# A change to a kernel

A Trainium2 kernel in raw Bass. Each change is traced through the code before it is run; then its result is given, and at the end why.

## The inputs

From the reference program:

~~~python
D_MODEL = 1024
BATCH = 1
SEQ = 1024
DEPTH = 1
N_META = 16
EPS = 1e-6
N_BRANCH = 4
POOL_WINDOWS = (2, 4, 8, 16)
POOL_GROUP = 64
POOL_W = POOL_GROUP * 4
MLA_HEADS = 8
QK_NOPE = 64
QK_ROPE = 32
V_DIM = 64
Q_RANK = 256
KV_RANK = 128
ROPE_THETA = 10000.0
MLA_W = MLA_HEADS * V_DIM
Q_BLOCK = 128
CONF_W = 256
CONF_K = 31
SC_W = 256
SC_K = 3
IN_SPLITS = (POOL_W, POOL_W,
             Q_RANK, KV_RANK, QK_ROPE, MLA_W,
             2 * CONF_W, CONF_W,
             3 * SC_W, SC_W,
             N_BRANCH * D_MODEL)
IN_W = sum(IN_SPLITS)
N_MEM = 256
D_MIX = D_MODEL
ML_HEADS = 4
ML_DH = D_MIX // 2 // ML_HEADS
ML_W = ML_HEADS * ML_DH
ML_CHUNK = 64
CONV_W = 4
FX_HEADS = 8
FX_DH = (D_MIX - ML_W) // FX_HEADS
FX_W = FX_HEADS * FX_DH
X_HEADS = 4
X_DH = D_MODEL // X_HEADS
D_FF = 4 * D_MODEL
IN_SIZES = (2 * ML_W, ML_W, ML_W, ML_HEADS, ML_HEADS, FX_W, FX_W, FX_W, FX_HEADS)
IN_COLS = 4 * ML_W + 2 * ML_HEADS + 3 * FX_W + FX_HEADS
def setup_inputs(seed=0):
    out = dict(first_inputs(seed))
    for name, value in second_inputs(seed + 1).items():
        if name != "x":
            out[name + "_2"] = value
    return out
def setup_inputs(seed=0):
    import zlib
    import numpy as np
    out = dict(_drawn_inputs(seed))
    spreads = {}
    factors = {'gate_bias': 8.0,
     'q_norm_g': 8.0,
     'kv_norm_g': 8.0,
     'conf_dw_b': 4.3,
     'conf_ln_g': 2.965,
     'conf_ln_b': 7.571,
     'ml_conv_b_2': 8.0,
     'ml_b_i_2': 64.0,
     'ml_b_f_2': 42.072,
     'fx_b_f_2': 34.928,
     'ln_x_2': 6.886,
     'ln_mem_2': 4.911}
    for name, (base, spread) in spreads.items():
        noise = np.random.default_rng([zlib.crc32(name.encode()), seed]).standard_normal(out[name].shape)
        drawn = base * np.exp(spread * noise) if base else spread * noise
        out[name] = __import__('jax').numpy.asarray(drawn.astype(out[name].dtype))
    for name, factor in factors.items():
        out[name] = (out[name] * factor).astype(out[name].dtype)
    return out
~~~

## The kernel

This version passes the check below. Parts that the changes do not touch are left out, as marked.

~~~python
from contextlib import ExitStack, contextmanager
import numpy as np
import concourse.bass as bass
from concourse import mybir
F32 = mybir.dt.float32
F32R = mybir.dt.float32r
ALU = mybir.AluOpType
ACT = mybir.ActivationFunctionType
AX = mybir.AxisListType
ds = bass.ds
P = 128
D = 1024
KT = D // P
S = 1024
ST = S // P
META = 16
L = META + S
A_PITCH = S + 64
HB = 512
# ... lines 20 to 58 left out
GROWS = ("pre", "post", "ln1", "lnx", "lnmem", "ln2", "lnf")
HEADS = 8
MLA_ORDER, MLA_BANKS = (0, 1, 7, 6, 5, 2, 4, 3), (4, 3, 0, 3, 0, 2, 3, 0)
FX_J = (3, 0, 2, 1)
FX_FIRST = (0, 4, 5, 8)
# ... lines 64 to 70 stand in the diff
def ffn_pair(u):
    return (2 + u) % 4
class Steps:
# ... lines 74 to 82 left out
        self.bank = banks
# ... lines 84 to 96 left out
TILES = (4, 5, 6, 7, 0, 1, 2, 3)
HALVES = {"w_o": 0, "ml_v": 2, "fx_v": 3, "w_out": 4, "w_xo": 6, "ffn": 8}
# ... lines 99 to 107 left out
        n0 = self.n
# ... lines 109 to 112 left out
def block_kernel(nc, x_d, meta_d, units_d, vecs_d, grows_d, consts_d, rope_d, poolw_d, mem_d, out_d):
# ... lines 114 to 117 left out
    memh_d = nc.dram_tensor("mem_hi_rows", [P, KT, 256], F32, kind="Internal").ap()
    meml_d = nc.dram_tensor("mem_lo_rows", [P, KT, 256], F32, kind="Internal").ap()
# ... lines 120 to 124 left out
    with ctx:
# ... lines 126 to 130 left out
        a_base = -(-nc.sbuf_base // 256) * 256
        A_hi = sb("A_hi", [P, KT, A_PITCH], F32R)[:, :, A_PITCH - L:A_PITCH]
        A_lo = sb("A_lo", [P, KT, A_PITCH], F32R)[:, :, A_PITCH - L:A_PITCH]
        w_raw = sb("w_raw", [P, 2, 1024])
        w_hi = sb("w_hi", [P, 2, 1024], F32R)
        w_lo = sb("w_lo", [P, 2, 1024], F32R)
        consts = sb("consts", [P, 4, P])
        ident, neg_future, neg_past, ones = (consts[:, j, :] for j in range(4))
# ... lines 139 to 148 left out
        def at(name, base, offset, shape, dt=F32):
# ... lines 150 to 153 left out
        def ar(name, offset, shape, dt=F32):
            return at(name, arena_base, offset, shape, dt)
        def xr(name, offset, shape, dt=F32):
# ... lines 157 to 160 left out
        X = xr("X", 0, [P, ST, D])
# ... lines 162 to 206 left out
        pv = ar("pv", 0, [P, 2, L])
# ... lines 208 to 218 left out
        rows = {nm: ar(f"row_{nm}", 16512 + 4096 * j, [P, S]) for j, nm in
# ... lines 220 to 226 left out
        ml_sq = ar("ml_sq", 61632, [P, ST, P])
        dmask = ar("dmask", 65728, [P, 2, P])
        conv = ar("conv", 66752, [P, 2, S])
# ... lines 230 to 242 stand in the diff
        x_p = ar("x_p", 24576, [P, 4, 256])
        x_pT = ar("x_pT", 28672, [P, 2, S])
# ... lines 245 to 252 stand in the diff
        U_hi = ar("U_hi", 0, [P, KT, S], F32R)
        U_lo = ar("U_lo", 32768, [P, KT, S], F32R)
        relu = ar("relu", 65536, [P, 2, S])
# ... lines 256 to 267 stand in the diff
        def pair(k):
            return ps[:, 2 * k:2 * k + 2, :]
        def quad(k):
# ... lines 271 to 274 left out
        w_hi_ready, w_lo_ready, unit_done = sem("w_hi_ready"), sem("w_lo_ready"), sem("unit_done")
# ... lines 276 to 280 left out
        s_norm = {k: sem(f"norm_{k}") for k in ("g", "std", "xn", "tr", "hi", "lo")}
        NORM = {"pre": (0, 0), "ln1": (9, 16), "lnmem": (17, 32), "lnx": (19, 48), "ln2": (27, 64)}
        STD = {"pre": 0, "ln1": 9, "lnmem": 17, "lnx": 19, "ln2": 27}
        NORM_END = {"pre": 9, "ln1": 17, "lnmem": 19, "lnx": 27, "ln2": 35}
# ... lines 285 to 287 left out
        def asems(tag, more):
            return {k: sem(f"{tag}_{k}") for k in ("projA", "aux", "qk", "negmax", "p", "t", "pt", "pv", "o", "oT", "res",
                                                   "out") + more}
        s_mla = asems("mla", ("proj", "projV", "hi"))
        fx = {k: sem(f"fx_{k}") for k in ("half", "q_hi", "q_lo", "dup0", "dup1", "sc", "nm", "p", "t", "ph", "pl", "vh", "vl", "pv",
                                          "o", "inv", "inv_out", "inv_in", "out", "ones")}
        mem_moved = sem("mem_moved")
        cz, cln_f, cln_m, cln_sq, cln_col, cln_std, cln_diag, cln_bc, cln_n, cln_s, cln_f2, cln_hi, cln_lo = (
            sem(f"conf_{k}") for k in ("z", "conv", "mean", "sq", "col", "std", "diag", "bc", "norm", "silu", "prod", "hi", "lo"))
# ... lines 297 to 305 left out
        sw = {k: sem(f"sweep_{k}") for k in ("ml_v", "fx_v", "w_out", "w_xo", "ffn")}
# ... lines 307 to 313 left out
        ff = {k: sem(f"ff_{k}") for k in ("relu", "sq", "hi", "lo")}
# ... lines 315 to 317 left out
        def _(sp):
            def load(n, slot, width, landed_from=None, n_static=None):
                sp.dma_start(w_raw[:, slot, 0:width], units_d[ds(n, 1), :, 0:width].rearrange("a p c -> (a p) c")
                             if not isinstance(n, int) else units_d[n, :, 0:width]).then_inc(w_landed[slot], 16)
            def fx_loads():
                n0 = FIRST["fx_heads"]
                def copies(m):
# ... lines 325 to 327 left out
                    sp.wait_ge(fx["q_hi"], 2 * m + 1)
                    sp.dma_start(fx_qb[0:64, e, cols].bitcast(F32), fx_qa[0:64, e, cols].bitcast(F32)).then_inc(landed, 16)
                    sp.wait_ge(fx["q_hi"], 2 * m + 2)
                    sp.dma_start(fx_ka[0:64, e, cols].bitcast(F32), fx_ka[64:128, e, cols].bitcast(F32)).then_inc(landed, 16)
# ... lines 332 to 350 stand in the diff
                sp.wait_ge(s_norm["lo"], NORM_END["lnmem"])
# ... lines 352 to 382 stand in the diff
                    fx_loads()
                elif name == "x_k":
                    continue
                elif name == "w_out":
                    for n in range(n0 + 2, n0 + 8):
                        sp.wait_ge(w_lo_ready, n - 1)
                        load(n, n % 2, 1024)
                elif iterations == 1:
                    for u, width in enumerate(widths):
                        if n0 + u >= 2:
                            sp.wait_ge(w_lo_ready, n0 + u - 1)
                        load(n0 + u, (n0 + u) % 2, width)
                else:
                    with sp.Fori(0, iterations) as i:
                        for u, width in enumerate(widths):
                            sp.wait_ge(w_lo_ready, i * len(widths) + (n0 + u - 1))
                            load(i * len(widths) + (n0 + u), (n0 + u) % 2, width)
            for o, t in enumerate(TILES):
                sp.wait_ge(lf_out, o + 1)
                sp.dma_start(out_t[:, t, :], lnf_t[1][:, o % 2, :]).then_inc(lf_st[o % 2], 16)
            sp.wait_ge(lf_st[0], 16 * ST // 2)
            sp.wait_ge(lf_st[1], 16 * ST // 2)
        @block.gpsimd
        def _(pool):
            def low(n, slot):
                pool.wait_ge(w_hi_ready, n + 1)
                nc.gpsimd.tensor_tensor(w_lo[:, slot, :], w_raw[:, slot, :], w_hi[:, slot, :].bitcast(F32),
                                        ALU.subtract).then_inc(w_lo_ready, 1)
            def lows(a, b):
                if a % 2:
                    low(a, 1)
                    a += 1
                with pool.Fori(0, (b - a) // 2) as i:
                    low(i * 2 + a, 0)
# ... lines 417 to 424 stand in the diff
            def new_x(o):
                t = TILES[o]
                pool.wait_ge(y_new, o + 1)
# ... lines 428 to 438 stand in the diff
            def value_low(h):
                i, c, e = h // 2, 64 * (h % 2), h % 2
                pool.wait_ge(fx["vh"], h + 1)
                nc.gpsimd.tensor_tensor(fx_vs[:, e, :, 64 - c:128 - c], fx_vraw[:, i, :, c:c + 64],
                                        fx_vs[:, e, :, c:c + 64].bitcast(F32), ALU.subtract).then_inc(fx["vl"], 1)
            def normalised(h, lows_done):
                rows = slice(64 * (h % 2), 64 * (h % 2) + 64)
# ... lines 446 to 479 stand in the diff
        def _(pe):
            def passes(outs, slot, off, kts, m, hi, lo, step=P, first=True, final=True):
                last = None
                for j, k in enumerate(kts):
                    o = off + j * step
                    for q, (w, v) in enumerate(((w_hi, hi), (w_hi, lo), (w_lo, hi))):
                        for out, cols in outs:
                            last = nc.tensor.matmul(out, w[:, slot, o:o + m], v[:, k, cols] if k is not None else v[:, cols],
                                                    start=(first and j == 0 and q == 0),
                                                    stop=(final and j == len(kts) - 1 and q == 2))
                return last
            def halves(k, rows=slice(0, P), off=META):
                return [(ps[rows, 2 * k, :], slice(off, off + HB)), (ps[rows, 2 * k + 1, :], slice(off + HB, off + S))]
            def unit(n, slot, k):
                pe.wait_ge(w_lo_ready, n + 1)
                passes(halves(k), slot, 0, range(KT), P, A_hi, A_lo).then_inc(unit_done, 1)
            def unit_meta(n, slot, k):
                pe.wait_ge(w_lo_ready, n + 1)
                q = L // 4
                passes([(ps[:, 4 * k + c, 0:q], slice(c * q, (c + 1) * q)) for c in range(4)], slot, 0, range(KT), P,
                       A_hi, A_lo).then_inc(unit_done, 1)
# ... lines 501 to 519 left out
            def lead_in(c0, n0, units, pairs=(0, 1), half=1):
                cols = slice(META + half * HB, META + (half + 1) * HB)
                def work(o):
# ... lines 523 to 525 left out
                    for u in range(units):
                        if o == 4:
                            pe.wait_ge(w_lo_ready, n0 + u + 1)
# ... lines 529 to 533 left out
            def lead_out(name, n0, units, pairs=(0, 1), half=0):
                pe.wait_ge(s_norm["lo"], NORM_END[name])
                for u in range(units):
                    passes(halves(pairs[u])[half:half + 1], (n0 + u) % 2, 0, range(KT), P, A_hi, A_lo).then_inc(unit_done, 1)
            def sweep_unit(n, slot, kp, hi, lo, off, tiles=TILES, free=None, signal=True, bank=0):
                pe.wait_ge(w_lo_ready, n + 1)
                last = None
                for o, t in enumerate(tiles):
                    if kp == 0 and free is not None:
                        free(o)
                    tok = slice(off + t * P, off + (t + 1) * P)
                    for j in range(2):
                        k = 2 * kp + j
                        for q, (v, w) in enumerate(((hi, w_hi), (hi, w_lo), (lo, w_hi))):
                            last = nc.tensor.matmul(ps[:, bank + t, :], v[:, k, tok], w[:, slot, j * HB:(j + 1) * HB],
                                                    start=(k == 0 and q == 0), stop=(k == KT - 1 and q == 2))
# ... lines 550 to 557 stand in the diff
                    for kp, (wh, wl, slot) in enumerate(held):
                        if o == 0:
                            pe.wait_ge(w_lo_ready, n + kp + 1)
                        for j in range(2):
                            k = 2 * kp + j
                            for q, (v, w) in enumerate(((hi, wh), (hi, wl), (lo, wh))):
                                last = nc.tensor.matmul(ps[:, t, :], v[:, k, tok], w[:, slot, j * HB:(j + 1) * HB],
                                                        start=(k == 0 and q == 0), stop=(k == KT - 1 and q == 2))
                        if o + 1 == ST:
                            last.then_inc(unit_done, 1)
                    if o + 1 < ST:
                        last.then_inc(bank_done, 1)
                    if then is not None:
                        then(o)
# ... lines 572 to 576 left out
            last.then_inc(s_norm["tr"], 1)
            n0 = FIRST["mla_in"]
            lead = lead_in(1, n0, 2, (2, 3), half=0)
            for t in range(ST):
# ... lines 581 to 583 left out
                transposes(lambda j: pre_t[1][:, (t + 1) % 2, j * P:(j + 1) * P],
                           lambda j: ps[:, 2 * (t % 2) + j // 4, (j % 4) * P:(j % 4 + 1) * P], KT).then_inc(s_norm["tr"], 1)
# ... lines 586 to 817 left out
            def sweep(name, split, hi, lo, off, evac, tiles=TILES, free=None):
                n0 = FIRST[name]
                sweep_half(name, split, hi, lo, off, tiles, free)
                for kp in range(4):
                    sweep_unit(n0 + 4 + kp, (n0 + kp) % 2, kp, hi, lo, off,
                               free=lambda o: pe.wait_ge(evac, tiles.index(TILES[o]) + 1))
# ... lines 824 to 904 left out
            for kp in range(4):
                sweep_unit(n0 + kp, (n0 + kp) % 2, kp, A_hi, A_lo, META, tiles=range(ST),
                           free=lambda o: pe.wait_ge(ml["osig"], 4) if o == 4 else
                           pe.wait_ge(ml["out"], 5) if o == 6 else None)
            n0 = FIRST["fx_heads"]
            def fx_half(m, bank, lo, hi):
                u, hb = m // 2, m % 2
                if lo == 0:
                    pe.wait_ge(w_lo_ready, n0 + u + 1)
# ... lines 914 to 916 left out
                for x in range(lo, hi):
                    k, q = x // 3, x % 3
                    w, v = ((w_hi, A_hi), (w_hi, A_lo), (w_lo, A_hi))[q]
                    last = nc.tensor.matmul(ps[:, bank, :], w[:, (n0 + u) % 2, k * P:(k + 1) * P], v[:, k, cols],
                                            start=(x == 0), stop=(x == 23))
                if hi == 24:
                    last.then_inc(*((fx["half"], 1) if hb == 0 else (unit_done, 1)))
# ... lines 924 to 930 stand in the diff
                    bank, at_ = FX_BANK[j][ab]
                    qs = slice((2 * j + ab) * P, (2 * j + ab + 1) * P)
                    for c in range(0, 256 * (j + 1), HB):
                        w = min(HB, 256 * (j + 1) - c)
                        out = ps[:, bank + c // HB, at_:at_ + w]
                        nc.tensor.matmul(out, fx_qa[:, e, qs], fx_ka[:, e, c:c + w], start=True, stop=False)
                        if c <= qs.start < c + w:
                            nc.tensor.matmul(ps[:, bank + c // HB, at_ + qs.start - c:at_ + qs.stop - c], fx_ident[:, :], fx_future[:, :],
# ... lines 939 to 954 left out
            def fx_values(h, s):
                k, e, j = 4 * h + s, h % 2, FX_J[s]
                pe.wait_ge(fx["pl"], FX_CHUNKS * h + FX_FIRST[s] + j + 1)
                if s == 0:
                    pe.wait_ge(fx["vl"], h + 1)
# ... lines 960 to 972 left out
                last.then_inc(fx["pv"], 1)
            def mem_tile(o):
                norm_tile("lnmem", mem_t_[1], o, 2 + o, lambda o: pe.wait_ge(sw["fx_v"], 2 * o + 6))
            def fx_fill(piece):
                if piece <= FX_FILL:
                    fx_half(3 + piece // 2, 7, 12 * (piece % 2), 12 * (piece % 2) + 12)
                else:
                    q = piece - FX_FILL - 1
                    n = FIRST["x_k"] + q
                    pe.wait_ge(w_lo_ready, n + 1)
                    if q == 0:
                        pe.wait_ge(fx["q_lo"], 4 * HEADS)
# ... lines 985 to 991 stand in the diff
            mem_tile(1)
            fx_half(1, 1, 0, 24)
            pe.wait_ge(s_norm["lo"], NORM_END["lnmem"])
# ... lines 995 to 997 left out
            for h in range(HEADS):
# ... lines 999 to 1013 left out
            fx_fill(4 * HEADS + 1)
            def fx_read(o):
                if o == 4:
                    pe.wait_ge(fx["pl"], FX_CHUNKS * HEADS)
                if o == 6:
                    pe.wait_ge(fx["o"], 4 * HEADS)
                if o == 7:
                    pe.wait_ge(xa["k"], KT)
            sweep_half("w_out", "mix", A_hi, A_lo, META, range(ST), fx_read)
            def lnx_tile(o):
                banks_read = {0: ST + 2, 1: ST + 4, 4: ST + 6}.get(o)
# ... lines 1025 to 1031 stand in the diff
            for hb in range(2):
# ... lines 1033 to 1041 stand in the diff
                pe.wait_ge(xa["vh"], i + 1)
                for dt in range(2):
                    if not last:
# ... lines 1045 to 1050 left out
            def xhead(i, first):
                if first:
                    pe.wait_ge(w_lo_ready, n0 + 1)
                    pe.wait_ge(s_norm["lo"], NORM_END["lnx"] - 1)
                    passes(halves(3)[1:2], n0 % 2, 0, range(KT), P, A_hi, A_lo)
                    pe.wait_ge(s_norm["lo"], NORM_END["lnx"])
                    passes(halves(3)[0:1], n0 % 2, 0, range(KT), P, A_hi, A_lo).then_inc(unit_done, 1)
# ... lines 1058 to 1090 left out
            sweep_half("w_xo", "xo", A_hi, A_lo, META, range(ST), lambda o: pe.wait_ge(xa["out"], 8) if o == 4 else None)
            n0 = FIRST["ffn"]
            ln2_lead = lead_in(NORM["ln2"][0], n0, 2, (2, 3))
            def ln2_tile(o):
                banks_read = {0: ST + 2, 1: ST + 4, 4: ST + 6, 5: ST + 8}.get(o)
                norm_tile("ln2", ln2_t[1], o, LN2_PAIRS[o], (lambda o: pe.wait_ge(sw["w_xo"], banks_read)) if banks_read else None)
            sweep_tiles(n0 - 4, wxo_hi, wxo_lo, A_hi, A_lo, META, lambda o: pe.wait_ge(sw["w_xo"], TILES[o] + 1),
# ... lines 1098 to 1103 left out
            def ffn_group(i, u0):
                n = i * 16 + n0
                for u in range(u0, 8):
                    if u0 == 0 and u < 4:
                        pe.wait_ge(sw["ffn"], i * 16 + (2 * u + 2))
                    if u >= 4:
                        pe.wait_ge(ff["relu"], i * 8 + (u - 3))
                    unit(n + u, (n0 + u) % 2, ffn_pair(u))
                for kp in range(4):
                    pe.wait_ge(ff["lo"], i * 8 + (2 * kp + 3))
# ... lines 1114 to 1120 stand in the diff
                                   free=lambda o: pe.wait_ge(sw["ffn"], i * 16 + (8 + o + 1)))
            ffn_group(0, 2)
            with pe.Fori(1, 3) as i:
# ... lines 1124 to 1126 left out
        def _(act):
            chain = Chain(act, act_chain)
            fn = nc.scalar.activation
# ... lines 1130 to 1143 stand in the diff
            def settle():
                act.sem_inc(settled, 1)
            def after(n_first, i, per, u):
                n = n_first + u
                if isinstance(i, int):
                    n += i * per
                    if n + 2 < UNITS:
                        act.wait_ge(unit_done, n + 1)
                        feed(n + 2, n % 2, (n + 2) // 2)
                else:
                    act.wait_ge(unit_done, i * per + (n + 1))
                    feed(i * per + (n + 2), n % 2, i * (per // 2) + (n + 2) // 2)
            def bank_ready(half, o, unit):
                if o + 1 < ST:
                    act.wait_ge(bank_done, 7 * half + o + 1)
                else:
                    act.wait_ge(unit_done, unit + 1)
            def done(n_first, i, per, u):
                act.wait_ge(unit_done, i * per + (n_first + u + 1))
            class Norm:
# ... lines 1164 to 1175 left out
                def high(self, o):
                    t = self.order[o]
                    act.wait_ge(s_norm["tr"], NORM[self.name][0] + o + 1)
                    fn(self.hi[:, :, self.off + t * P:self.off + (t + 1) * P],
                       pair(self.pairs[o % len(self.pairs)]).rearrange("p a (b c) -> p (a b) c", c=P), ACT.Copy)\
                        .then_inc(s_norm["hi"], 1)
# ... lines 1182 to 1372 left out
            def split_hi(src, ready, tiles=range(KT)):
                for k in tiles:
                    ready(k)
                    fn(A_hi[:, k, META:L], src[:, k, :], ACT.Copy).then_inc(sp_hi, 1)
# ... lines 1377 to 1384 left out
            def take_y(hb, o, t):
# ... lines 1386 to 1388 left out
                fn(Y[:, t, hb * HB:(hb + 1) * HB], ps[:, t, :], ACT.Identity).then_inc(y_cp, 1)
                if hb:
                    fn(stat[:, 24 + t:25 + t], stat[:, c:c + 1], ACT.Sqrt, scale=1.0 / D, bias=stat[:, 16 + t:17 + t])\
# ... lines 1392 to 1414 stand in the diff
            n0 = FIRST["ml_if"]
            done(n0, 0, 1, 0)
            act.wait_ge(r_f, 1)
            chain(fn(rows["u"][ML_F_ROW:ML_F_ROW + 4, :], ps[0:4, 0:2, :], ACT.Identity, bias=vec("b_i", rows=slice(0, 4))))
            act.sem_inc(r_f, 1)
            after(n0, 0, 1, 0)
            act.wait_ge(r_f, 3)
            hi64 = slice(64, 128)
            chain(fn(rows["e"][hi64, :], rows["f"][hi64, :], ACT.Abs))
            chain(fn(rows["e"][hi64, :], rows["e"][hi64, :], ACT.Exp, scale=-1.0))
            chain(fn(rows["e"][hi64, :], rows["e"][hi64, :], ACT.Ln, bias=1.0))
            act.sem_inc(r_ln, 1)
            act.wait_ge(s_norm["lo"], NORM_END["ln1"])
# ... lines 1428 to 1432 left out
            act.dma_start(negm_d, rows["t"][ML_F_ROW:ML_F_ROW + 4, :]).then_inc(rows_out, 16)
            f8 = slice(FX_F_ROW, FX_F_ROW + 8)
            for e, (c_row, minus) in enumerate((("f", "e"), ("lf", "t"))):
                act.dma_start(c_d[:, e, :], rows[c_row][f8, :]).then_inc(rows_out, 16)
                act.dma_start(nc_d[:, e, :], rows[minus][f8, :]).then_inc(rows_out, 16)
            for o, t in enumerate(TILES):
                bank_ready(HALVES["ml_v"], o, n0 + 3)
                fn(ml_v[:, t, :, 0:P], ps[:, t, :].rearrange("p (a b) -> p a b", b=P), ACT.Identity).then_inc(sw["ml_v"], 1)
# ... lines 1441 to 1513 left out
            lnmem = Norm("lnmem", lambda t: mem_x[:, t, :], mem_t_, mem_hi, range(2), 0, 0, (2, 3))
# ... lines 1515 to 1518 left out
            def fx_high(m):
                u, hb = m // 2, m % 2
                bank, e, cols = (7 if m >= 2 else m), u % 2, slice(hb * HB, hb * HB + HB)
                if hb == 0:
                    act.wait_ge(fx["half"], u + 1)
                else:
                    act.wait_ge(unit_done, n0 + u + 1)
                fn(fx_qa[0:64, e, cols], ps[0:64, bank, :], ACT.Copy, scale=0.125).then_inc(fx["q_hi"], 1)
                fn(fx_ka[64:128, e, cols], ps[64:128, bank, :], ACT.Copy).then_inc(fx["q_hi"], 1)
            def fx_value_high(h):
                i, c, e = h // 2, 64 * (h % 2), h % 2
                if h >= 2:
                    act.wait_ge(fx["pv"], 4 * (h - 1))
                fn(fx_vs[:, e, :, c:c + 64], fx_vraw[:, i, :, c:c + 64], ACT.Copy).then_inc(fx["vh"], 1)
            def fx_scores_of(j, ab):
                bank, at_ = FX_BANK[j][ab]
                n = (2 * j + ab + 1) * P
                return ps[:, bank:bank + 2, :].rearrange("p a b -> p (a b)")[:, at_:at_ + n] if n > HB else ps[:, bank, at_:at_ + n]
            def fx_probs(h, s, ab):
# ... lines 1538 to 1545 left out
                fn(fx_p[:, o:o + n], fx_scores_of(j, ab), ACT.Exp, bias=stat[:, 64 + 8 * e + qb:65 + 8 * e + qb],
                   accum_out=stat[:, 80 + 8 * e + qb:81 + 8 * e + qb]).then_inc(fx["p"], 1)
            def fx_turned(h, s, cs):
                k, j = 4 * h + s, FX_J[s]
                for c in cs:
                    g = FX_CHUNKS * h + FX_FIRST[s] + c
# ... lines 1552 to 1557 stand in the diff
                n = FIRST["x_k"] + q
                act.wait_ge(unit_done, n + 1)
# ... lines 1560 to 1574 stand in the diff
                for s in range(4):
                    j, k = FX_J[s], 4 * h + s
                    following = (h, s + 1) if s < 3 else (h + 1, 0)
                    fx_turned(h, s, range(0, min(2, j + 1)))
                    if k % 2 and 3 + k // 2 < 2 * HEADS:
                        fx_high(3 + k // 2)
                    if k > FX_FILL:
                        x_key(k - FX_FILL - 1)
                    if following[0] < HEADS:
# ... lines 1584 to 1602 left out
            n0 = FIRST["w_out"]
            act.sem_inc(xa["v"], 1)
# ... lines 1605 to 1621 stand in the diff
            for hb in range(2):
                for kp in range(4):
                    after(n0 + 4 * hb, 0, 4, kp)
                fn(x_v[:, :, hb * HB:hb * HB + HB], ps[:, 2:4, :], ACT.Identity).then_inc(xa["v"], 1)
            n0 = FIRST["x_heads"]
            def xout(i, dt):
                act.wait_ge(xa["o"], i * 2 + (dt + 1))
                settle()
                fn(x_o[:, ds(i * 2 + dt, 1), :].rearrange("p a c -> p (a c)"), pair(3 - dt), ACT.Identity).then_inc(xa["out"], 1)
            def xhead(i, first):
                for u in range(2):
                    act.wait_ge(unit_done, i * 2 + (n0 + u + 1))
                    fn(x_q[:, u, :], pair(3 - u), ACT.Identity).then_inc(xa["q"], 1)
                    if u == 0:
                        after(n0, i, 2, 0)
# ... lines 1637 to 1653 left out
                after(n0 + 1, i, 2, 0)
# ... lines 1655 to 1659 left out
            xout(3, 1)
            split_hi(x_o, lambda k: act.wait_ge(xa["out"], max(6, k + 1)), range(4, KT))
# ... lines 1662 to 1678 stand in the diff
            n0 = FIRST["ffn"]
            def ffn_group(i):
                for u in range(8):
                    act.wait_ge(unit_done, i * 16 + (n0 + u + 1))
# ... lines 1683 to 1685 left out
                    after(n0, i, 16, u)
                    act.wait_ge(ff["sq"], i * 8 + (u + 1))
                    fn(U_hi[:, u, :], relu2[:, :], ACT.Copy).then_inc(ff["hi"], 1)
# ... lines 1689 to 1701 left out
            for o, t in enumerate(TILES):
                act.wait_ge(sw["ffn"], 8 + 56 + o + 1)
# ... lines 1704 to 1706 left out
        def _(dve):
            chain = Chain(dve, dve_chain)
            v = nc.vector
            class Norm:
# ... lines 1711 to 1726 left out
                def low(self, o):
                    dve.wait_ge(s_norm["hi"], self.c0 + o + 1)
                    cols = slice(self.off + self.order[o] * P, self.off + (self.order[o] + 1) * P)
                    v.tensor_tensor(self.lo[:, :, cols], pair(self.pairs[o % len(self.pairs)]).rearrange("p a (b c) -> p (a b) c", c=P),
                                    self.hi[:, :, cols].bitcast(F32), ALU.subtract).then_inc(s_norm["lo"], 1)
# ... lines 1732 to 2040 left out
            def ml_head(i, next_k):
# ... lines 2042 to 2086 left out
                dve.sem_inc(ml["out"], 1)
            with dve.Fori(0, 3) as i, chain.loop(i, 3, 6 + 6):
                ml_head(i, True)
            ml_head(3, False)
# ... lines 2091 to 2098 stand in the diff
                bank, e, cols = (7 if m >= 2 else m), u % 2, slice(hb * HB, hb * HB + HB)
                dve.wait_ge(fx["q_hi"], 2 * m + 1)
                v.scalar_tensor_tensor(fx_qa[64:128, e, cols], ps[0:64, bank, :], 0.125, fx_qa[0:64, e, cols].bitcast(F32),
                                       ALU.mult, ALU.subtract).then_inc(fx["q_lo"], 1)
                dve.wait_ge(fx["q_hi"], 2 * m + 2)
                v.tensor_tensor(fx_kb[0:64, e, cols], ps[64:128, bank, :], fx_ka[64:128, e, cols].bitcast(F32),
                                ALU.subtract).then_inc(fx["q_lo"], 1)
            def fx_scores_of(j, ab):
                bank, at_ = FX_BANK[j][ab]
# ... lines 2108 to 2123 left out
            def fx_take(h, s):
# ... lines 2125 to 2127 left out
                dve.wait_ge(fx["pv"], k + 1)
# ... lines 2129 to 2139 left out
            lnmem = Norm("lnmem", lambda t: mem_x[:, t, :], mem_t_, mem_hi, mem_lo, range(2), 0, 0, (2, 3))
            lnmem.xn()
            lnmem.xn()
# ... lines 2143 to 2148 stand in the diff
                fx_maximum(0, 0, ab)
            for h in range(HEADS):
                for s in range(4):
# ... lines 2152 to 2154 left out
                    if k % 2 and 3 + k // 2 < 2 * HEADS:
                        fx_low_parts(3 + k // 2)
                    if following[0] < HEADS:
# ... lines 2158 to 2172 left out
            def residual(key, i, hb, last_unit, then=None, tiles=TILES):
                half = HALVES[key] + hb
# ... lines 2175 to 2184 left out
            lnx = Norm("lnx", lambda t: X[:, t, :], lnx_t, A_hi, A_lo, TILES, 32, META, LNX_PAIRS)
# ... lines 2186 to 2231 left out
            dve.sem_inc(sw["ffn"], 8)
            dve.sem_inc(ff["lo"], 1)
# ... lines 2234 to 2239 left out
                    v.tensor_tensor(U_lo[:, u, :], relu2[:, :], U_hi[:, u, :].bitcast(F32), ALU.subtract).then_inc(ff["lo"], 1)
# ... lines 2241 to 2259 left out
def _units(i):
# ... lines 2261 to 2282 left out
        for hb in range(2):
            for kp in range(4):
                put(slabs(w, kp, hb * HB))
    off = {}
# ... lines 2287 to 2289 left out
        off[nm] = c
# ... lines 2291 to 2332 left out
    for kp in range(4):
# ... lines 2334 to 2340 left out
    for kp in range(4):
# ... lines 2342 to 2428 left out
~~~

## The check

Each version is built for the chip and then run in the instruction-level simulator with its race detector on. The run must end, and the outputs must be finite and agree with the reference within bounds. A version can fail by a data race, a semaphore race, a deadlock, NaN or inf, wrong values, a read of memory that it has not written, or a refusal by the build. The simulator fills memory that was never written with NaN and refuses most reads of bytes that still belong to an earlier tile. The race detector takes semaphore waits and drains, with what follows from them, as order. Queue order serves between TensorE's matmuls and transposes, except in the row-tile case below; on another engine it does not order a compute instruction's write after an earlier compute instruction's read, whatever the distance. It also counts as data races, when nothing orders them, two engines on one PSUM bank and 32-partition quadrant, reads included; two matmuls from different row tiles of one tiling mode into one bank and quadrant; and two Pool instructions in which different Q7 cores both read or both write the same 16 partitions, the cores being counted from each operand's start partition. A wait on an engine's compute instruction covers its earlier compute instructions. Most reads of SBUF or PSUM bytes last written under another tensor's name are refused, padding included.

## Change 1, to the kernel above

~~~diff
--- before.py
+++ after.py
@@ -64,7 +64,7 @@
 FX_CHUNKS = 10
 FX_FILL = 25
 FX_P_AT = {3: (0, 896), 0: (1920, 2048), 2: (0, 640), 1: (1920, 2304)}
-FX_T_AT = {3: 0, 0: 4, 2: 0, 1: 4}
+FX_T_AT = {3: 0, 0: 4, 2: 0, 1: 3}
 FX_BANK = {3: ((0, 0), (2, 0)), 0: ((0, 0), (0, 256)), 2: ((2, 0), (0, 0)), 1: ((2, 0), (3, 0))}
 LN2_PAIRS = (2, 3, 2, 3, 0, 1, 0, 1)
 LNX_PAIRS = (2, 3, 2, 3, 0, 2, 0, 2)
@@ -230,13 +230,13 @@
         fx_vraw = xr("fx_vraw", 16384, [P, 4, ST, P])
         fx_qa, fx_ka = ar("fx_qa", 0, [P, 2, S], F32R), ar("fx_ka", 8192, [P, 2, S], F32R)
         fx_qb, fx_kb = ar("fx_qb", 16384, [P, 2, S], F32R), ar("fx_kb", 24576, [P, 2, S], F32R)
-        fx_th, fx_tl = ar("fx_th", 32768, [P, 6, HB], F32R), ar("fx_tl", 45056, [P, 6, HB], F32R)
-        fx_p = ar("fx_p", 57344, [P, 2816])
-        fx_vs = ar("fx_vs", 68608, [P, 2, ST, P], F32R)
-        fx_o = ar("fx_o", 76800, [P, S])
-        fx_inv = ar("fx_inv", 80896, [P, S])
-        fx_low = ar("fx_low", 84992, [P, 2, 256])
-        fx_ident, fx_future = ar("fx_ident", 87040, [P, P], F32R), ar("fx_future", 87552, [P, P], F32R)
+        fx_th, fx_tl = ar("fx_th", 32768, [P, 5, HB], F32R), ar("fx_tl", 43008, [P, 5, HB], F32R)
+        fx_p = ar("fx_p", 53248, [P, 2816])
+        fx_vs = ar("fx_vs", 64512, [P, 2, ST, P], F32R)
+        fx_o = ar("fx_o", 72704, [P, S])
+        fx_low = ar("fx_low", 76800, [P, 2, 256])
+        fx_ident, fx_future = ar("fx_ident", 78848, [P, P], F32R), ar("fx_future", 79360, [P, P], F32R)
+        fx_inv = ar("fx_inv", 79872, [P, S])
         x_kT = ar("x_kT", 88064, [P, KT, 256])
         x_v = ar("x_v", 8192, [P, 2, D])
         x_q = ar("x_q", 16384, [P, 2, S])
@@ -245,8 +245,10 @@
         x_vh = ar("x_vh", 36864, [P, 2, 256])
         x_o = ar("x_o", 38912, [P, KT, S])
         mem_x = ar("mem_x", 74944, [P, 2, D])
-        mem_hi = ar("mem_hi", 53504, [P, KT, 256], F32R)
-        mem_lo = ar("mem_lo", 61696, [P, KT, 256], F32R)
+        mem_hi = ar("mem_hi", 79872, [P, KT, 256], F32R)
+        mem_lo = ar("mem_lo", 88064, [P, KT, 256], F32R)
+        mem_hi_x = ar("mem_hi_x", 65536, [P, KT, 256], F32R)
+        mem_lo_x = ar("mem_lo_x", 73728, [P, KT, 256], F32R)
         mem_t_ = (ar("lnmem_g", 69888, [P, D]), mem_x, ar("lnmem_sq", 61696, [P, D]))
         lnx_t = norm_temps("lnx", 16384)
         ln2_t = norm_temps("ln2", 0)
@@ -256,12 +258,11 @@
         relu2 = ar("relu2", 73728, [P, S])
         lnf_t = tuple(nc.alloc_sbuf_tensor_at(f"lnf_{nm}", shape, F32, offset=a_base + o) for nm, shape, o in
                       (("g", [P, D], 0), ("xn", [P, 2, D], 4096), ("sq", [P, D], 12288)))
-        wo_hi, wo_lo = ar("wo_hi", 57856, [P, 2, 1024], F32R), ar("wo_lo", 66048, [P, 2, 1024], F32R)
-        wxo_hi, wxo_lo = ar("wxo_hi", 16384, [P, 2, 1024], F32R), ar("wxo_lo", 24576, [P, 2, 1024], F32R)
-        wout_hi, wout_lo = ar("wout_hi", 32768, [P, 2, 1024], F32R), ar("wout_lo", 40960, [P, 2, 1024], F32R)
+        wo_hi, wo_lo = ar("wo_hi", 57856, [P, 4, 1024], F32R), ar("wo_lo", 74240, [P, 4, 1024], F32R)
+        wxo_hi, wxo_lo = ar("wxo_hi", 16384, [P, 4, 1024], F32R), ar("wxo_lo", 72192, [P, 4, 1024], F32R)
+        wout_hi, wout_lo = ar("wout_hi", 32768, [P, 4, 1024], F32R), ar("wout_lo", 49152, [P, 4, 1024], F32R)
         a_lo_base = a_base + KT * A_PITCH * 4
-        mem_hi_a = nc.alloc_sbuf_tensor_at("mem_hi_a", [P, KT, 256], F32R, offset=a_base + 6 * A_PITCH * 4)
-        mem_lo_a = nc.alloc_sbuf_tensor_at("mem_lo_a", [P, KT, 256], F32R, offset=a_lo_base + 6 * A_PITCH * 4)
+        mem_hi_a, mem_lo_a = A_hi[:, 4:8, META:META + HB], A_lo[:, 4:8, META:META + HB]
         wff_hi = nc.alloc_sbuf_tensor_at("wff_hi", [P, 2, 1024], F32R, offset=a_lo_base)
         wff_lo = nc.alloc_sbuf_tensor_at("wff_lo", [P, 2, 1024], F32R, offset=a_lo_base + 8192)
         ps = ctx.enter_context(nc.psum_tensor("ps", [P, 8, HB], F32))
@@ -332,19 +333,22 @@
                     if hb == 0:
                         sp.dma_start(fx_qb[66:68, e, :].bitcast(F32), c_d[u]).then_inc(landed, 16)
                         sp.dma_start(fx_kb[64:66, e, :].bitcast(F32), nc_d[u]).then_inc(landed, 16)
-                def inverse(h):
-                    rows = slice(64 * (h % 2), 64 * (h % 2) + 64)
+                def inverse_out(h):
                     sp.wait_ge(fx["inv"], h + 1)
                     sp.dma_start(inv_d[h % 2].rearrange("q p -> p q"), stat[:, 16 + 8 * (h % 2):24 + 8 * (h % 2)],
                                  allow_slow_non_contiguous=True).then_inc(fx["inv_out"], 16)
+                def inverse_in(h):
+                    rows = slice(64 * (h % 2), 64 * (h % 2) + 64)
                     sp.wait_ge(fx["inv_out"], 16 * (h + 1))
                     if h >= 2:
                         sp.wait_ge(fx["out"], h - 1)
                     sp.dma_start(fx_inv[rows, :], inv_d[h % 2].rearrange("q p -> (q p)").rearrange("(a c) -> a c", a=1)
                                  .to_broadcast([64, S])).then_inc(fx["inv_in"], 16)
-                for n in range(n0, n0 + 3):
+                def next_load(n):
                     sp.wait_ge(w_lo_ready, n - 1)
                     load(n, n % 2, 1024)
+                for n in range(n0, n0 + 4):
+                    next_load(n)
                 sp.wait_ge(fx["ones"], 1)
                 for m in range(2):
                     copies(m)
@@ -352,31 +356,36 @@
                 sp.dma_start(memh_d, mem_hi[:, :, :].bitcast(F32)).then_inc(mem_moved, 16)
                 sp.dma_start(meml_d, mem_lo[:, :, :].bitcast(F32)).then_inc(mem_moved, 16)
                 copies(2)
-                def next_load(n):
-                    sp.wait_ge(w_lo_ready, n - 1)
-                    load(n, n % 2, 1024)
+                sp.wait_ge(mem_moved, 32)
                 for h in range(6):
-                    next_load(n0 + 3 + h)
+                    next_load(n0 + 4 + h)
                     copies(2 * h + 3)
+                    if h:
+                        inverse_in(h - 1)
                     copies(2 * h + 4)
-                    inverse(h)
-                next_load(n0 + 9)
-                sp.wait_ge(unit_done, n0 + 8)
-                sp.wait_ge(mem_moved, 32)
-                sp.dma_start(mem_hi_a[:, :, :].bitcast(F32), memh_d).then_inc(mem_moved, 16)
-                sp.dma_start(mem_lo_a[:, :, :].bitcast(F32), meml_d).then_inc(mem_moved, 16)
+                    if h == 5:
+                        sp.wait_ge(fx["half"], HEADS)
+                        sp.dma_start(mem_hi_a.bitcast(F32), memh_d.rearrange("p (a b) c -> p a (b c)", b=2)).then_inc(mem_moved, 16)
+                        sp.dma_start(mem_lo_a.bitcast(F32), meml_d.rearrange("p (a b) c -> p a (b c)", b=2)).then_inc(mem_moved, 16)
+                    inverse_out(h)
+                next_load(n0 + 10)
                 copies(15)
-                for n in range(n0 + 10, n0 + 13):
-                    next_load(n)
-                inverse(6)
-                for n in range(n0 + 13, n0 + 17):
-                    next_load(n)
-                inverse(7)
+                inverse_in(5)
+                next_load(n0 + 11)
+                next_load(n0 + 12)
+                inverse_out(6)
+                next_load(n0 + 13)
+                next_load(n0 + 14)
+                inverse_in(6)
+                next_load(n0 + 15)
+                next_load(n0 + 16)
+                inverse_out(7)
                 next_load(n0 + 17)
-                sp.wait_ge(fx["o"], 4 * HEADS)
+                inverse_in(7)
+                sp.wait_ge(fx["out"], HEADS)
                 sp.wait_ge(mem_moved, 64)
-                sp.dma_start(mem_hi[:, :, :].bitcast(F32), memh_d).then_inc(mem_moved, 16)
-                sp.dma_start(mem_lo[:, :, :].bitcast(F32), meml_d).then_inc(mem_moved, 16)
+                sp.dma_start(mem_hi_x[:, :, :].bitcast(F32), memh_d).then_inc(mem_moved, 16)
+                sp.dma_start(mem_lo_x[:, :, :].bitcast(F32), meml_d).then_inc(mem_moved, 16)
             for name, iterations, widths in SEGMENTS:
                 n0 = FIRST[name]
                 if name == "fx_heads":
@@ -417,8 +426,8 @@
                     low(i * 2 + (a + 1), 1)
                 if (b - a) % 2:
                     low(b - 1, 0)
-            def low_held(n, e_hi, e_lo):
-                for u in range(2):
+            def low_held(n, e_hi, e_lo, count):
+                for u in range(count):
                     pool.wait_ge(w_hi_ready, n + u + 1)
                     nc.gpsimd.tensor_tensor(e_lo[:, u, :], w_raw[:, (n + u) % 2, :], e_hi[:, u, :].bitcast(F32),
                                             ALU.subtract).then_inc(w_lo_ready, 1)
@@ -428,11 +437,11 @@
                 nc.gpsimd.tensor_tensor(X[:, t, :], X[:, t, :], Y[:, t, :], ALU.add).then_inc(x_new, 1)
             a = FIRST["w_o"] + 4
             lows(0, a)
-            low_held(a, wo_hi, wo_lo)
-            lows(a + 2, a + 4)
+            low_held(a, wo_hi, wo_lo, 4)
+            low(a + 4, 0)
+            low(a + 5, 1)
             for o in range(1, ST - 1):
                 new_x(o)
-            low(a + 4, 0)
             new_x(ST - 1)
             b = FIRST["w_xo"] + 4
             n0 = FIRST["fx_heads"]
@@ -446,34 +455,31 @@
                 pool.wait_ge(fx["inv_in"], 16 * (h + 1))
                 pool.wait_ge(fx["o"], 4 * h + 4)
                 pool.wait_ge(w_lo_ready, lows_done)
-                pool.wait_ge(fx["vl"], min(h + 2, 8))
+                pool.wait_ge(fx["vl"], min(h + 3, 8))
                 nc.gpsimd.tensor_tensor(mix[rows, 4 + h // 2, :], fx_o[rows, :], fx_inv[rows, :], ALU.mult).then_inc(fx["out"], 1)
                 pool.wait_ge(fx["out"], h + 1)
-            lows(a + 5, n0 + 2)
+            lows(a + 6, n0 + 2)
             value_low(0)
             value_low(1)
             low(n0 + 2, n0 % 2)
             for h in range(7):
-                if h >= 1:
-                    normalised(h - 1, n0 + h + 3)
                 low(n0 + h + 3, (n0 + h + 3) % 2)
                 if h >= 1:
                     value_low(h + 1)
-            for n in range(n0 + 10, n0 + 14):
+                    normalised(h - 1, n0 + h + 4)
+            for n in range(n0 + 10, n0 + 18):
                 low(n, n % 2)
-            normalised(6, n0 + 14)
-            for n in range(n0 + 14, n0 + 18):
-                low(n, n % 2)
+            normalised(6, n0 + 18)
             normalised(7, n0 + 18)
             e = FIRST["w_out"] + 4
             for n in range(n0 + 18, e):
                 low(n, n % 2)
-            low_held(e, wout_hi, wout_lo)
-            lows(e + 2, b)
-            low_held(b, wxo_hi, wxo_lo)
+            low_held(e, wout_hi, wout_lo, 4)
+            lows(e + 4, b)
+            low_held(b, wxo_hi, wxo_lo, 4)
             c = UNITS - 4
-            lows(b + 2, c)
-            low_held(c, wff_hi, wff_lo)
+            lows(b + 4, c)
+            low_held(c, wff_hi, wff_lo, 2)
             for n in range(c + 2, UNITS):
                 low(n, n % 2)
         @block.tensor
@@ -550,8 +556,10 @@
                     if kp == 3 and signal and o + 1 < len(tiles):
                         last.then_inc(bank_done, 1)
                 last.then_inc(unit_done, 1)
-            def sweep_tiles(n, e_hi, e_lo, hi, lo, off, free, then=None):
-                held = ((e_hi, e_lo, 0), (e_hi, e_lo, 1), (w_hi, w_lo, n % 2), (w_hi, w_lo, (n + 1) % 2))
+            def sweep_tiles(n, e_hi, e_lo, hi, lo, off, free, then=None, two=False):
+                held = [(e_hi, e_lo, kp) for kp in range(4)]
+                if two:
+                    held[2:] = [(w_hi, w_lo, n % 2), (w_hi, w_lo, (n + 1) % 2)]
                 for o, t in enumerate(TILES):
                     free(o)
                     tok = slice(off + t * P, off + (t + 1) * P)
@@ -924,7 +932,7 @@
             def fx_scores(h, s):
                 e, j = h % 2, FX_J[s]
                 if s == 0:
-                    pe.wait_ge(fx["ones"], 1)
+                    pe.wait_ge(fx["ones"], 2)
                     pe.wait_ge(fx["q_lo"], 4 * h + 4)
                     pe.wait_ge(fx["dup0"] if e == 0 else fx["dup1"], 96 * (h // 2 + 1))
                 for ab in range(2):
@@ -985,7 +993,12 @@
                         pe.wait_ge(mem_moved, 64)
                     else:
                         pe.wait_ge(xa["k"], q)
-                    passes([(ps[:, 7, 0:256], slice(0, 256))], n % 2, 0, range(KT), P, mem_hi_a, mem_lo_a).then_inc(unit_done, 1)
+                    for x in range(24):
+                        k = x // 3
+                        w, v = ((w_hi, mem_hi_a), (w_hi, mem_lo_a), (w_lo, mem_hi_a))[x % 3]
+                        last = nc.tensor.matmul(ps[:, 7, 0:256], w[:, n % 2, k * P:(k + 1) * P],
+                                                v[:, k // 2, (k % 2) * 256:(k % 2) * 256 + 256], start=(x == 0), stop=(x == 23))
+                    last.then_inc(unit_done, 1)
             pe.wait_ge(sw["fx_v"], 2)
             fx_half(0, 0, 0, 24)
             mem_tile(0)
@@ -1025,7 +1038,6 @@
                 norm_tile("lnx", lnx_t[1], o, LNX_PAIRS[o], (lambda o: pe.wait_ge(sw["w_out"], banks_read)) if banks_read else None)
             sweep_tiles(FIRST["w_out"] + 4, wout_hi, wout_lo, A_hi, A_lo, META, lambda o: pe.wait_ge(sw["w_out"], TILES[o] + 1),
                         lambda o: lnx_tile(o - 3) if o >= 3 else None)
-            lnx_tile(5)
             n0 = FIRST["x_v"]
             pe.wait_ge(sw["w_out"], 2 * ST)
             pe.wait_ge(mem_moved, 96)
@@ -1033,9 +1045,9 @@
                 pe.wait_ge(xa["v"], hb + 1)
                 for kp in range(4):
                     n = n0 + 4 * hb + kp
-                    sweep_unit(n, n % 2, kp, mem_hi, mem_lo, 0, tiles=range(2), signal=False, bank=2)
-                    if hb == 0 and kp < 2:
-                        lnx_tile(6 + kp)
+                    sweep_unit(n, n % 2, kp, mem_hi_x, mem_lo_x, 0, tiles=range(2), signal=False, bank=2)
+                    if hb == 0 and kp < 3:
+                        lnx_tile(5 + kp)
             n0 = FIRST["x_heads"]
             def xvalues(i, last=False):
                 pe.wait_ge(xa["pt"], i * 8 + 8)
@@ -1114,7 +1126,7 @@
                     sweep_unit(n + (8 + kp), (n0 + kp) % 2, kp, U_hi, U_lo, 0,
                                free=lambda o: pe.wait_ge(ff["relu"], i * 8 + (5 + o // 2)))
                 if isinstance(i, int) and i == 3:
-                    sweep_tiles(n + 12, wff_hi, wff_lo, U_hi, U_lo, 0, lambda o: pe.wait_ge(sw["ffn"], i * 16 + (8 + o + 1)))
+                    sweep_tiles(n + 12, wff_hi, wff_lo, U_hi, U_lo, 0, lambda o: pe.wait_ge(sw["ffn"], i * 16 + (8 + o + 1)), two=True)
                 else:
                     for kp in range(4):
                         sweep_unit(n + (12 + kp), (n0 + kp) % 2, kp, U_hi, U_lo, 0,
@@ -1130,14 +1142,19 @@
             def feed(n, slot, half):
                 act.wait_ge(w_landed[slot], (half + 1) * 16)
                 fn(w_hi[:, slot, :], w_raw[:, slot, :], ACT.Copy).then_inc(w_hi_ready, 1)
-            def feed_held(n, e_hi):
-                for u in range(2):
+            def feed_held(n, e_hi, count=2):
+                for u in range(count):
                     act.wait_ge(w_landed[(n + u) % 2], ((n + u) // 2 + 1) * 16)
                     fn(e_hi[:, u, :], w_raw[:, (n + u) % 2, :], ACT.Copy).then_inc(w_hi_ready, 1)
             def feed_half(n, e_hi):
                 act.wait_ge(unit_done, n - 1)
                 feed_held(n, e_hi)
                 feed(n + 2, n % 2, (n + 2) // 2)
+            def feed_four(n, e_hi):
+                feed_held(n, e_hi, 4)
+                for m in (n + 4, n + 5):
+                    act.wait_ge(unit_done, m - 5)
+                    feed(m, m % 2, m // 2)
             def feed_last(n):
                 act.wait_ge(unit_done, n)
                 feed(n + 3, (n + 3) % 2, (n + 3) // 2)
@@ -1392,23 +1409,21 @@
                         .then_inc(y_std, 1)
             for kp in range(2):
                 after(n0, 0, 8, kp)
-            feed_half(n0 + 4, wo_hi)
+            feed_held(n0 + 4, wo_hi, 4)
+            act.wait_ge(unit_done, n0 + 3)
+            feed(n0 + 8, n0 % 2, (n0 + 8) // 2)
             for t in range(ST):
-                if t == ST - 1:
-                    feed_last(n0 + 4)
                 take_y(0, t, t)
+            feed(n0 + 9, (n0 + 9) % 2, (n0 + 9) // 2)
             act.wait_ge(y_sq, 1)
             ln1 = Norm("ln1", lambda t: X[:, t, :], ln1_t, A_hi, TILES, 32, META, (2, 3),
                        ready=lambda o: act.wait_ge(x_new, o + 1))
             for o, t in enumerate(TILES):
                 if o >= 4:
                     ln1.high(o - 4)
-                if o == ST - 1:
-                    after(n0, 0, 8, 6)
                 take_y(1, o, t)
                 if o:
                     ln1.stats()
-            after(n0, 0, 8, 7)
             ln1.stats()
             for o in range(4, ST):
                 ln1.high(o)
@@ -1552,6 +1567,8 @@
                     act.wait_ge(fx["t"], g + 1)
                     if k >= 2 and c == 0:
                         act.wait_ge(fx["pv"], k - 1)
+                    if k >= 2 and c == 3:
+                        act.wait_ge(fx["pv"], k)
                     w = HB if c < j else 384
                     fn(fx_th[:, FX_T_AT[j] + c, 0:w], ps[:, 4 + g % 2, 0:w], ACT.Copy).then_inc(fx["ph"], 1)
             def x_key(q):
@@ -1560,15 +1577,15 @@
                 fn(x_kT[:, q, :], ps[:, 7, 0:256], ACT.Copy).then_inc(xa["k"], 1)
                 feed(n + 2, n % 2, (n + 2) // 2)
             fx_high(0)
+            act.wait_ge(s_norm["tr"], NORM_END["lnmem"])
             lnmem.high(0)
             lnmem.high(1)
             fx_high(1)
             feed(n0 + 2, n0 % 2, (n0 + 2) // 2)
+            fx_high(2)
             act.wait_ge(sw["fx_v"], ST)
-            act.wait_ge(mem_moved, 32)
             fx_value_high(0)
             fx_value_high(1)
-            fx_high(2)
             for ab in range(2):
                 fx_probs(0, 0, ab)
             for h in range(HEADS):
@@ -1605,17 +1622,13 @@
             for u in range(2):
                 after(n0, 0, 8, u)
             act.wait_ge(fx["pv"], 4 * HEADS)
-            feed_half(n0 + 4, wout_hi)
-            feed_last(n0 + 4)
+            feed_four(n0 + 4, wout_hi)
             lnx = Norm("lnx", lambda t: X[:, t, :], lnx_t, A_hi, TILES, 32, META, LNX_PAIRS,
                        ready=lambda o: act.wait_ge(sw["w_out"], ST + o + 1))
             for o in range(ST):
                 if o >= 4:
                     lnx.high(o - 4)
-                if o == ST - 1:
-                    after(n0, 0, 8, 6)
                 lnx.stats()
-            after(n0, 0, 8, 7)
             for o in range(4, ST):
                 lnx.high(o)
             n0 = FIRST["x_v"]
@@ -1662,17 +1675,13 @@
             n0 = FIRST["w_xo"]
             for u in range(2):
                 after(n0, 0, 8, u)
-            feed_half(n0 + 4, wxo_hi)
-            feed_last(n0 + 4)
+            feed_four(n0 + 4, wxo_hi)
             ln2 = Norm("ln2", lambda t: X[:, t, :], ln2_t, A_hi, TILES, 0, META, LN2_PAIRS,
                        ready=lambda o: act.wait_ge(sw["w_xo"], ST + o + 1))
             for o in range(ST):
                 if o >= 4:
                     ln2.high(o - 4)
-                if o == ST - 1:
-                    after(n0, 0, 8, 6)
                 ln2.stats()
-            after(n0, 0, 8, 7)
             for o in range(4, ST):
                 ln2.high(o)
             act.wait_ge(s_norm["lo"], NORM_END["ln2"])
@@ -2091,8 +2100,7 @@
             dve.wait_ge(ml["out"], 5)
             chain(v.memset(fx_qb[64:68, :, :].bitcast(F32), 1.0))
             chain(v.memset(fx_kb[64:68, :, :].bitcast(F32), 1.0))
-            v.tensor_copy(fx_ident[:, :], ident)
-            v.tensor_copy(fx_future[:, :], neg_future).then_inc(fx["ones"], 1)
+            dve.sem_inc(fx["ones"], 1)
             n0 = FIRST["fx_heads"]
             def fx_low_parts(m):
                 u, hb = m // 2, m % 2
@@ -2143,6 +2151,8 @@
             fx_low_parts(0)
             lnmem.low(0)
             lnmem.low(1)
+            v.tensor_copy(fx_ident[:, :], ident)
+            v.tensor_copy(fx_future[:, :], neg_future).then_inc(fx["ones"], 1)
             fx_low_parts(1)
             fx_low_parts(2)
             for ab in range(2):
~~~

### Trace

1. Hunks in order.
 - `FX_T_AT[1]` goes from 4 to 3.
 - `fx_th` and `fx_tl` shrink to 5 chunks. `fx_p`, `fx_vs`, `fx_o`, `fx_low`, `fx_ident`, `fx_future` and `fx_inv` move.
 - `mem_hi`/`mem_lo` move to 79872/88064. New names `mem_hi_x`/`mem_lo_x` sit at 65536/73728.
 - `wo_*`, `wxo_*` and `wout_*` grow to four units. `mem_hi_a`/`mem_lo_a` become views of `A_hi`/`A_lo`.
 - SP: `inverse` is split in two, loads are issued earlier, and the `mem_moved` copies are re-placed.
 - Pool: `low_held` takes a count, and `normalised` and the `low` calls are reordered.
 - PE: `sweep_tiles` holds four units, `fx["ones"]` is awaited at 2, x_k reads the new view, and `lnx_tile(5)` to `lnx_tile(7)` move into the x_v loop.
 - ACT: `fx_turned` gains a wait, `feed_four` is added, several `after` calls go, and a `tr` wait precedes `lnmem.high`.
 - DVE: the ident/future copies move after `lnmem.low(1)`.

2. Is a chunk of `fx_th` overwritten before its values are used? With `FX_J = (3, 0, 2, 1)`, s=0 uses slots 0-3, s=1 slot 4, s=2 slots 0-2 and s=3 slots 3-4. Head 1, s=0 has k=4: c=0 waits pv>=3, so steps 0-2 are done, and slots 0-2 were last used by k=2. Slot 3 was used by k=3, and `if k >= 2 and c == 3` waits pv>=4. At s=3 (k=7), pv>=6 covers k=4 (slot 3) and k=5 (slot 4). Reuse is covered.

3. Byte ranges: `fx_th` 32768-43008, `fx_tl` to 53248, `fx_p` to 64512, `fx_vs` to 72704, `fx_o` to 76800, `fx_low` to 78848, ident to 79360, future to 79872, `fx_inv` to 83968. `mem_x` is 74944-83136, so its second tile meets `mem_hi` at 79872. `act.wait_ge(s_norm["tr"], NORM_END["lnmem"])` waits for 19, meaning both memory tiles are transposed before `lnmem.high(0)`. `fx_ident` overlays `mem_x` too, but DVE writes it after `lnmem.low(1)`, which waits on `hi`, itself behind tr=19. PE's `pe.wait_ge(fx["ones"], 2)` covers both copies. SP needs only the first increment, for the memset rows.

4. Does `fx_inv` destroy `mem_hi` before it is saved? SP now runs `sp.wait_ge(mem_moved, 32)` before its head loop, and `inverse_in(0)` comes at h=1, so the save is complete. `x_kT` overlays `mem_lo`, but PE waits mem_moved>=64 before the first x_k unit and ACT waits that unit. The ACT wait that was removed is replaced by these.

5. `mem_hi_a` is rows 4-7, columns META to META+512 of `A_hi`, shape [P,4,512]; the DRAM rearrangement gives the same shape. The write waits `fx["half"]` at 8, so every hb=0 half is complete; only m=15 can remain. Its column expression is left out, as are the lines that split mix into `A_hi`, so their order against this view cannot be judged. The matmul indexing `v[:, k // 2, (k % 2) * 256:...]` matches the layout.

6. SP/Pool order at h=5 and 6: `next_load(n0+10)` waits for low(n0+8), which Pool issues at its h=5. `inverse_in(5)` waits `fx["out"]`>=4, supplied by normalised(3). Pool's normalised(5) waits w_lo_ready n0+10 and vl 8, both from its own preceding instructions. The ACT placement of `fx_value_high` is left out; the printed lines close no cycle here. `mem_hi_x` and `mem_lo_x` at 65536-81920 are written after `fx["out"]`>=8, hence after all PE values and Pool reads in that range, and `wout_lo` ends at exactly 65536.

7. Weight feeding for w_out, with W = FIRST["w_out"]. `after(n0,0,8,0)` and `(…,1)` feed W+2 and W+3. `feed_four(W+4)` feeds W+4..W+7 into `wout_hi`, then W+8 after unit_done>=W+3 and W+9 after unit_done>=W+4. Slots are free: W+8 replaces W+2, and W+9 replaces W+3. Pool's `low_held(e, ..., 4)` then `lows(e + 4, b)` matches. The removed `after(…,6)` and `after(…,7)` fed W+8 and W+9, so the total stays right. The last unit fed before x_v is W+9 = V+1, with V = FIRST["x_v"] = W+8.

8. Now the moved lnx tiles. PE's `sweep_tiles` callback runs `lnx_tile(o - 3) if o >= 3`, o=3..7, giving tiles 0..4. The x_v loop then runs `sweep_unit(n, ...)` first and `if hb == 0 and kp < 3: lnx_tile(5 + kp)` after it:
 - kp=0: unit V, then tile 5.
 - kp=1: unit V+1, then tile 6.
 - kp=2: unit V+2, then tile 7.
 
 Is unit V+2 available by then? `sweep_unit` opens with `pe.wait_ge(w_lo_ready, n + 1)`, so it waits for V+3. Pool's `low(V+2)` waits `w_hi_ready` V+3, raised only by ACT's feed of V+2. That feed is `after(n0 + 4 * hb, 0, 4, kp)` with hb=0, kp=0, in the x_v block.

9. What stands before that feed on ACT? `for o in range(4, ST): lnx.high(o)`, and then `n0 = FIRST["x_v"]`. `high(7)` contains `act.wait_ge(s_norm["tr"], NORM[self.name][0] + o + 1)` = 19+7+1 = 27. After tile 6, `tr` is 26; the 27th increment is from `lnx_tile(7)`, which sits behind PE's unit V+2. So ACT waits tr=27, PE waits w_lo_ready=V+3, Pool waits w_hi_ready=V+3, and ACT has not reached the feed. Could the removed order have avoided this? It ran `lnx_tile(6 + kp)` for kp<2, so tile 7 followed V+1, already fed. The new placement closes a cycle.

10. Could another feed reach V+2 early? `feed_four` ends at n+5 = W+9 = V+1. The printed ACT lines run from `feed_four` through the lnx loops directly to the x_v loop, with no other feed. Nor can another norm supply `tr`: ln2 starts later in PE order. PE executes its waits in queue order, so tile 7 cannot pass unit V+2. The cycle holds on every schedule.

11. Remaining places. `wxo_hi` now reaches 32768 over `x_p` and part of `x_pT`. Its feed waits unit_done of w_xo unit 1, and the first w_xo sweep unit needs `xa["out"]` 8, so the attention reads are over. The last ffn sweep keeps two held units with `two=True` and `feed_held` keeps count=2, which agree. In w_o, the feed of unit +9 follows all `take_y(0, ...)`, whose wait lines are left out.

12. Ranking: the cycle ACT `lnx.high(7)` → PE `lnx_tile(7)` behind x_v unit 2 → Pool `low` → ACT feed of that unit is certain. The unseen `A_hi` split order is only a possibility. The forecast is a deadlock at the start of x_v.

Verdict before the run: it deadlocks (chance of passing: 3 in 100).

### Result

The version deadlocked.

~~~text
DeadlockException: Deadlock detected!
simulate(): machine quiescent with 43 timeline(s) still parked — deadlock:
  core 0 I-1205: parked on SemWait { wait: SyncWait { sync_type: semaphore, id: 102, ant_name: Some("w_hi_ready"), wait_mode: sem_ge_reg, wait_value: None, wait_reg: Some("Pool_tmp_1202") }, receive_overhead_ns: 35 }
  core 0 I-14607: parked on SemWait { wait: SyncWait { sync_type: semaphore, id: 120, ant_name: Some("norm_tr"), wait_mode: sem_ge_imm, wait_value: Some(27), wait_reg: None }, receive_overhead_ns: 8 }
  core 0 I-17430: parked on SemWait { wait: SyncWait { sync_type: semaphore, id: 121, ant_name: Some("norm_hi"), wait_mode: sem_ge_imm, wait_value: Some(27), wait_reg: None }, receive_overhead_ns: 7 }
[cut]
~~~

## Trying a fix

Steps 8 to 10 found it. In the message the `norm_tr` wait for 27 is ACT's `lnx.high(7)`, and the `norm_hi` wait for 27 is DVE's `low(7)`. Pool waits on `w_hi_ready`. The rest is cut. The repair must issue `lnx_tile(7)` before x_v unit 2.

~~~diff
--- before.py
+++ after.py
@@ -1046,7 +1046,7 @@
                 for kp in range(4):
                     n = n0 + 4 * hb + kp
-                    sweep_unit(n, n % 2, kp, mem_hi_x, mem_lo_x, 0, tiles=range(2), signal=False, bank=2)
                     if hb == 0 and kp < 3:
                         lnx_tile(5 + kp)
+                    sweep_unit(n, n % 2, kp, mem_hi_x, mem_lo_x, 0, tiles=range(2), signal=False, bank=2)
             n0 = FIRST["x_heads"]
             def xvalues(i, last=False):
~~~

Tile 7 now follows unit V+1, already fed, so ACT can pass `lnx.high(7)` and feed V+2. Tiles 5 to 7 use banks 4, 5, 0 and 1, while x_v uses banks 2 and 3. All three tiles stay inside the x_v loop, and no count changes. The remaining risk is a race or a stale read in the moved buffers or the `A_hi` view, which the deadlock may have hidden. Chance of passing: 81 in 100.

The patched version passed the check.

The pass confirms that tile 7 ahead of unit V+2 opens the cycle; the patched version was not run on a chip. The patch cures the fault. It gives up placing tiles 5 to 7 behind units V to V+2; tile 5 still moves behind the waits that open x_v. "The repair must issue `lnx_tile(7)` before x_v unit 2" is too strong: ACT could feed V+2 before `lnx.high(7)`.

## Why change 1 failed

The deciding rule comes from the code: a wait holds back everything later on its engine, so a feed that stands behind a wait cannot serve work that must come before the signal for that wait. Before the change tile 7 followed unit V+1, which was already fed, so the same ACT loop was harmless. A chip would hang too (not run), since these are real semaphore waits on in-order streams.

The trace in hindsight. Steps 8 and 9 decided it, and step 10 excluded another feed. Step 1 is false in saying that `lnx_tile(5)` to `lnx_tile(7)` move into the x_v loop: tiles 6 and 7 were already there, after V and V+1; only tile 5 moves in, and the other two slip one trip. Step 4 is false in "The ACT wait that was removed is replaced by these": that wait of mem_moved 32 guarded `fx_p` and `fx_vs` against the old `mem_hi` and `mem_lo` (53504 to 69888). The new `fx_vs` ends at 72704, below `mem_hi` at 79872, so that need is gone. Step 5 (the mix split), step 6 (`fx_value_high`) and step 11 (`take_y`) rested on left-out lines. The patched version leaves those places unchanged, so its pass settles them for the simulator only.

To carry over. When a producer step moves one trip later in a loop, check that the unit it now follows is not fed by an engine that first waits for that step. List the feeds that the consumer issues only after its last wait, here `lnx.high(7)` before the feed of V+2.
